# A change to a kernel

A Trainium2 kernel in Tile. Each change is traced through the code before it is run; then its result is given, and at the end why.

## The inputs

From the reference program:

~~~python
D_MODEL = 1024
BATCH = 1
SEQ = 256
DEPTH = 1
HEAD_DIM = 64
NSA_HEADS = 8
NSA_KV_GROUPS = 2
NSA_REP = NSA_HEADS // NSA_KV_GROUPS
CMP_BLOCK = 32
CMP_STRIDE = 16
CMP_HIDDEN = 128
SLC_BLOCK = 64
SLC_TOP = 16
NSA_WINDOW = 512
NSA_QBLOCK = 64
FORCE_SCORE = 1.0e4
DIL_CONFIGS = ((128, 1), (512, 4), (2048, 16))
DIL_GROUPS = 3
DIL_HEADS_PER_GROUP = 4
DIL_HEADS = DIL_GROUPS * DIL_HEADS_PER_GROUP
DIL_QBLOCK = 128
D_FF = 2816
CONV_WIDTH = 3
RMS_EPS = 1e-6
NEG_INF = -1e30
D_IN = (NSA_HEADS * HEAD_DIM + 6 * NSA_KV_GROUPS * HEAD_DIM + 3 * NSA_HEADS
        + 3 * DIL_HEADS * HEAD_DIM + 2 * D_MODEL)
kernel_name = "hybrid_nsa_dilated_gated_merge"
_drawn_inputs = setup_inputs
def setup_inputs(seed: int = 0) -> dict:
    key = jax.random.key(seed)
    ks = jax.random.split(key, 20)
    f = jnp.float32
    dh = HEAD_DIM
    def nrm(k, shape, scale):
        return jax.random.normal(k, shape, f) * scale
    return {
        "x": jax.random.normal(ks[0], (BATCH, SEQ, D_MODEL), f),
        "g_mix": 1.0 + nrm(ks[1], (DEPTH, D_MODEL), 0.01),
        "w_in": nrm(ks[2], (DEPTH, D_MODEL, D_IN), D_MODEL ** -0.5),
        "pe_cmp_k": nrm(ks[3], (DEPTH, CMP_BLOCK, dh), 0.1),
        "w_cmp_k1": nrm(ks[4], (DEPTH, CMP_BLOCK * dh, CMP_HIDDEN), (CMP_BLOCK * dh) ** -0.5),
        "w_cmp_k2": nrm(ks[5], (DEPTH, CMP_HIDDEN, dh), CMP_HIDDEN ** -0.5),
        "pe_cmp_v": nrm(ks[6], (DEPTH, CMP_BLOCK, dh), 0.1),
        "w_cmp_v1": nrm(ks[7], (DEPTH, CMP_BLOCK * dh, CMP_HIDDEN), (CMP_BLOCK * dh) ** -0.5),
        "w_cmp_v2": nrm(ks[8], (DEPTH, CMP_HIDDEN, dh), CMP_HIDDEN ** -0.5),
        "w_proj_nsa": nrm(ks[9], (DEPTH, NSA_HEADS * dh, D_MODEL), (NSA_HEADS * dh) ** -0.5),
        "w_proj_dil": nrm(ks[10], (DEPTH, DIL_HEADS_PER_GROUP * dh, D_MODEL), (DIL_HEADS_PER_GROUP * dh) ** -0.5),
        "w_out": nrm(ks[11], (DEPTH, D_MODEL, D_MODEL), D_MODEL ** -0.5),
        "g_ffn": 1.0 + nrm(ks[12], (DEPTH, D_MODEL), 0.01),
        "w_up": nrm(ks[13], (DEPTH, D_MODEL, 2 * D_FF), D_MODEL ** -0.5),
        "conv_w": nrm(ks[14], (DEPTH, CONV_WIDTH, D_FF), CONV_WIDTH ** -0.5),
        "conv_b": nrm(ks[15], (DEPTH, D_FF), 0.01),
        "w_down": nrm(ks[16], (DEPTH, D_FF, D_MODEL), D_FF ** -0.5),
        "g_final": 1.0 + nrm(ks[17], (D_MODEL,), 0.01),
    }
def setup_inputs(seed=0):
    import zlib
    import numpy as np
    out = dict(_drawn_inputs(seed))
    spreads = {}
    factors = {'g_mix': 8.0,
     'pe_cmp_k': 8.0,
     'pe_cmp_v': 9.743,
     'g_ffn': 30.866,
     'conv_b': 41.613,
     'g_final': 33.064}
    for name, (base, spread) in spreads.items():
        noise = np.random.default_rng([zlib.crc32(name.encode()), seed]).standard_normal(out[name].shape)
        drawn = base * np.exp(spread * noise) if base else spread * noise
        out[name] = __import__('jax').numpy.asarray(drawn.astype(out[name].dtype))
    for name, factor in factors.items():
        out[name] = (out[name] * factor).astype(out[name].dtype)
    return out
~~~

## The kernel

This version passes the check below. Parts that the changes do not touch are left out, as marked.

~~~python
from contextlib import ExitStack
import numpy as np
import concourse.bass as bass
import concourse.bacc as bacc
import concourse.masks as masks
import concourse.tile as tile
from concourse import mybir
from concourse.bass_utils import run_bass_kernel_spmd
F32 = mybir.dt.float32
F32R = mybir.dt.float32r
I32 = mybir.dt.int32
AF = mybir.ActivationFunctionType
OP = mybir.AluOpType
PSUM = bass.MemoryType.PSUM
S = 256
# ... lines 16 to 26 left out
SLOPE_B = [float(s) for s in (2.0 ** (-8.0 * np.arange(1, 13) / 12)).astype(np.float32)]
DIL = [((0, 0), (2, 0)), ((1, 0), (0, 1)), ((2, 1), (1, 1)), ((0, 2), (2, 2)), ((1, 2), (0, 3)), ((2, 3), (1, 3))]
INS = ["x", "g_mix", "w_in", "pe_cmp_k", "w_cmp_k1", "w_cmp_k2", "pe_cmp_v", "w_cmp_v1", "w_cmp_v2",
       "w_proj_nsa", "w_proj_dil", "w_out", "g_ffn", "w_up", "conv_w", "conv_b", "w_down", "g_final"]
def blocks(w):
# ... lines 32 to 39 left out
    for c in (1304, 2072):
        cols = [(c + (4 * g + s) * 64, c + (4 * g + s) * 64 + 64) for pair in DIL for g, s in pair]
# ... lines 42 to 46 left out
    for j in range(NF + LAG):
        if j < NF:
            b += [kc(wu, (c, c + 256)) for c in (j * 256, DFF + j * 256)]
        if j >= LAG:
            b.append(kc(wd[(j - LAG) * 256:(j - LAG + 1) * 256], (0, D)))
    return [m.reshape(128, -1) for m in b]
def small(w):
    def t(v):
        return v.reshape(-1, 128).T
    return np.concatenate([t(w["g_mix"]), t(w["g_ffn"]), t(w["conv_b"]), t(w["conv_w"]), t(w["pe_cmp_k"]),
                           t(w["pe_cmp_v"]), w["w_cmp_k2"][0], w["w_cmp_v2"][0]], axis=1)
class Unit:
    def __init__(self, n, mm, evac=None, split=None, pre=None):
        self.n, self.mm, self.evac, self.split, self.pre = n, mm, evac, split, pre
        self.raw = self.hi = self.lo = None
def build(ctx, tc, a, out):
    nc = tc.nc
    V, A, P, T = nc.vector, nc.scalar, nc.gpsimd, nc.tensor
    const = ctx.enter_context(tc.tile_pool(name="const", bufs=1))
    wraw = ctx.enter_context(tc.tile_pool(name="wraw", bufs=3))
    wsp = ctx.enter_context(tc.tile_pool(name="wsp", bufs=3))
    ps = ctx.enter_context(tc.tile_pool(name="ps", bufs=2, space=PSUM))
    ctx.enter_context(tc.manual_schedule())
    def pd(shape, tag="d"):
        return ps.tile([128] + shape, F32, name="ps_" + tag, tag=tag, bufs=1 if tag == "s" else 2)
    xT = const.tile([128, 8, S], F32, name="xT")
    sm_ = const.tile([128, 264], F32, name="small")
    ident = const.tile([128, 128], F32, name="ident")
    masks.make_identity(nc, ident)
# ... lines 76 to 84 left out
    def split_hi(u, c0=0, c1=None):
        c1 = c1 or u.n
        A.activation(u.hi[:, c0:c1], u.raw[:, c0:c1], AF.Copy)
# ... lines 88 to 110 left out
    def parts(groups, w_stationary=True, start=True, stop=True):
        banks = set()
        for (bank, po, ks) in groups:
            for (wh, wl, xh, xl) in ks:
                for x in (xh, xl):
                    l, r = (wh, x) if w_stationary else (x, wh)
                    T.matmul(po, l, r, start=start and bank not in banks, stop=False, skip_group_check=True)
                    banks.add(bank)
        for (bank, po, ks) in groups:
            for n, (wh, wl, xh, xl) in enumerate(ks):
                l, r = (wl, xh) if w_stationary else (xh, wl)
                T.matmul(po, l, r, start=False, stop=stop and n == len(ks) - 1, skip_group_check=True)
# ... lines 123 to 126 left out
    hTh = const.tile([128, 8, S], F32R, name="hTh")
    hTl = const.tile([128, 8, S], F32R, name="hTl")
# ... lines 129 to 132 left out
    def split_x(kt, g):
        A.activation(hTh[:, kt], xT[:, kt], AF.Copy, scale=g[:, kt:kt + 1])
        V.scalar_tensor_tensor(hTl[:, kt], xT[:, kt], g[:, kt:kt + 1], hTh.bitcast(F32)[:, kt],
                               op0=OP.mult, op1=OP.subtract)
    def mean_sq(acc, tag):
        p = pd([2], tag)
        for t in range(2):
            T.matmul(p[:, t:t + 1], acc[:, t * 128:(t + 1) * 128], inv_d, start=True, stop=True)
        return p
    def rstd_of(p, name):
        rs = const.tile([128, 2], F32, name=name)
        A.activation(rs, p, AF.Identity, bias=epsc)
        P.tensor_tensor(out=rs, in0=rs, in1=nhalf, op=OP.pow)
        return rs
    def rows_of(rs, name, tag):
        p = pd([S], tag)
        for t in range(2):
            T.matmul(p[:, t * 128:(t + 1) * 128], rs[:, t:t + 1].to_broadcast([128, 128]), ident,
                     start=True, stop=True)
        R = const.tile([128, S], F32, name=name)
        A.activation(R, p, AF.Copy)
# ... lines 154 to 156 left out
    st = ExitStack()
    att = st.enter_context(tc.tile_pool(name="att", bufs=1))
    qa = att.tile([128, 4, S], F32, name="qa")
    Vn = att.tile([128, 2, 280], F32, name="Vn")
    qb = att.tile([128, 6, S], F32, name="qb")
    kb = att.tile([128, 6, S], F32, name="kb")
    vb = att.tile([128, 2, 3, 256], F32, name="vb")
    QS = att.tile([128, 8, S], F32R, name="QS")
    KH = att.tile([128, 2, 2, S], F32R, name="KH")
    KL = att.tile([128, 2, S], F32R, name="KL")
    XC = att.tile([128, 4, 520], F32R, name="XC", tag="MB")
    gates = att.tile([128, 2, 24], F32, name="gates")
    oah = att.tile([128, 4, S], F32R, name="oah")
    oal = att.tile([128, 4, S], F32R, name="oal")
    obh = att.tile([128, 2, S], F32R, name="obh")
    obl = att.tile([128, 2, S], F32R, name="obl")
    rt = {}
    def mmT(u, tiles, k, xh, xl, tag="d"):
        p = pd([len(tiles), S], tag)
        wh, wl = w3(u, k)
        parts([(0, p[:, i], [(wh[:, kt, c * 128:c * 128 + 128], wl[:, kt, c * 128:c * 128 + 128], xh[:, kt], xl[:, kt])
                             for kt in range(k)]) for i, c in enumerate(tiles)])
# ... lines 179 to 181 left out
    def mm_chunks(chunks, hooks=()):
        def f(u):
            hk = dict(hooks)
            u.p = pd([2, S])
            wh, wl = w3(u, 8)
            k0 = 0
            for n in chunks:
                for q, (l, r) in enumerate(((wh, hTh), (wl, hTh), (wh, hTl))):
                    for i in range(2):
                        for kt in range(k0, k0 + n):
                            T.matmul(u.p[:, i], l[:, kt, i * 128:i * 128 + 128], r[:, kt],
                                     start=kt == 0 and i == 0 and q == 0, stop=kt == 7 and q == 2,
                                     skip_group_check=True)
# ... lines 195 to 198 left out
    def mm_nat(u, n):
        wh, wl = w3(u, 8)
        if 2 * n <= 512:
            p = pd([2, n])
            u.p = [p[:, 0], p[:, 1]]
        else:
            p = pd([2, 512], "s")
# ... lines 206 to 210 left out
    def ev_cmp(u):
        R = rt["R"]
        t = att.tile([128, 2, 2, 128], F32, name="E", tag="E", bufs=2)
        f = att.tile([128, 4, 256], F32, name="PT", tag="PT", bufs=2)
        for i in range(2):
            p = u.p[:, i].rearrange("p (s two) -> p two s", two=2)
            Rv = R.rearrange("p (s two) -> p two s", two=2)
            for g in range(2):
                for par in range(2):
                    V.tensor_tensor(out=t[par * 64:par * 64 + 64, i, g, :], in0=p[g * 64:g * 64 + 64, par],
                                    in1=Rv[g * 64:g * 64 + 64, par], op=OP.mult)
            for hf in range(2):
                P.tensor_tensor(out=f[:, 2 * i + hf].rearrange("p (c m) -> p c m", m=8),
                                in0=t[:, i].rearrange("p g (c m) -> p (g c) m", m=8),
                                in1=peT[:, None, i * 16 + hf * 8:i * 16 + hf * 8 + 8].to_broadcast([128, 32, 8]),
                                op=OP.add)
        xr["f"] = f
    def split_cmp(i):
        f = xr["f"][:, 2 * i:2 * i + 2]
        hi, lo = XC[:, 2 * i:2 * i + 2, 0:256], XC[:, 2 * i:2 * i + 2, 256:512]
        A.activation(hi, f, AF.Copy)
        P.tensor_sub(lo, f, XC.bitcast(F32)[:, 2 * i:2 * i + 2, 0:256])
    def mm_first(u):
        split_tiles(units[2])
        split_range(units[2], 0, 1120)
        ps_ = [pd([2, S]) for _ in range(2)]
        k0 = 0
        for n in CHUNKS:
            for v in range(2):
# ... lines 240 to 242 left out
                for q, (l, r) in enumerate(((wh, hTh), (wl, hTh), (wh, hTl))):
                    for i in range(2):
                        for kt in range(k0, k0 + n):
                            T.matmul(u.p[:, i], l[:, kt, i * 128:i * 128 + 128], r[:, kt],
                                     start=kt == 0 and i == 0 and q == 0, stop=kt == 7 and q == 2,
                                     skip_group_check=True)
# ... lines 249 to 252 left out
    units.append(Unit(2048, mm_first, ev_cmp))
    def ev_k(dst, lo, n=2, scale=None):
        def f(u):
            if scale is None:
                V.tensor_tensor(out=dst[:, lo:lo + n], in0=u.p, in1=bc(rt["R"], n), op=OP.mult)
            else:
                V.scalar_tensor_tensor(dst[:, lo:lo + n], u.p, scale, bc(rt["R"], n), op0=OP.mult, op1=OP.mult)
# ... lines 260 to 263 left out
    def ev_ka(u):
        k = att.tile([128, 2, S], F32, name="E", tag="E", bufs=2)
        V.tensor_tensor(out=k, in0=u.p, in1=bc(rt["R"], 2), op=OP.mult)
        for g in range(2):
            h = slice(g * 64, g * 64 + 64)
            o = slice(64 - g * 64, 128 - g * 64)
            A.activation(KH[h, g], k[h], AF.Copy)
            V.tensor_sub(KL[h], k[h], KH.bitcast(F32)[h, g])
            A.activation(KH[o, g], k[h], AF.Copy)
    units.append(Unit(2048, lambda u: None, ev_ka))
# ... lines 274 to 277 left out
    def w1_hi(u):
        for i in range(2):
            d, _, r = w1_parts(u, i)
            A.activation(d[:, :, 0], r, AF.Copy)
# ... lines 282 to 285 left out
    def mm_w1(i):
        def f(u):
            if i == 0:
                rt["ph"] = pd([2, 2, 128])
            p = rt["ph"]
            for m in range(16):
# ... lines 292 to 294 left out
                T.matmul(p[0:64, i].rearrange("p h c -> p (h c)"), x, w[:, m % 8], start=m == 0, stop=m == 15,
                         skip_group_check=True)
        return f
    def ev_v(u):
        for t in range(2):
            A.activation(Vn[:, t, :], u.p[t], AF.Copy, scale=rt["rs"][:, t:t + 1])
    def gates_of():
        A.activation(gates, Vn[:, :, 256:280], AF.Exp, scale=-1.0)
        V.tensor_scalar(gates, gates, 1.0, None, op0=OP.add)
        V.reciprocal(gates, gates)
    units.append(Unit(2240, lambda u: mm_nat(u, 280), ev_v))
    def q_parts(i):
        for g in range(2):
            h = slice(g * 64, g * 64 + 64)
            o = slice(64 - g * 64, 128 - g * 64)
            q = slice(g * 4 + 2 * i, g * 4 + 2 * i + 2)
            A.activation(QS[h, q], qa[h, 2 * i:2 * i + 2], AF.Copy)
            V.tensor_sub(QS[o, q], qa[h, 2 * i:2 * i + 2], QS.bitcast(F32)[h, q])
    units.append(Unit(2048, mm_plain, ev_k(qa, 0, scale=-0.125)))
    units.append(Unit(2048, mm_w1(0), split=(w1_hi, w1_lo)))
    units.append(Unit(2048, mm_plain, ev_k(qa, 2, scale=-0.125)))
    units.append(Unit(2048, mm_w1(1), split=(w1_hi, w1_lo)))
    for i in range(3):
        units.append(Unit(2048, mm_plain, ev_k(qb, 2 * i, scale=-0.125)))
    for i in range(3):
        units.append(Unit(2048, mm_plain, ev_k(kb, 2 * i)))
    def ev_vb(i):
        def f(u):
            for t in range(2):
                A.activation(vb[:, t, i, :], u.p[t], AF.Copy, scale=rt["rs"][:, t:t + 1])
        return f
    for i in range(3):
        units.append(Unit(2048, lambda u: mm_nat(u, 256), ev_vb(i)))
    ML = {}
    def ev_ml(i):
        def f(u):
            ab = i // 4
            if i % 4 == 0:
                ML[ab] = att.tile([128, 8, S], F32, name="ML%d" % ab, tag="MA" if ab == 0 else "MB")
            ev_k(ML[ab], 2 * (i % 4))(u)
        return f
    for i in range(8):
        units.append(Unit(2048, mm_plain, ev_ml(i)))
    mixh, mixl = [], []
    def mix_out(i, h):
        if h == 0:
            mixh.append(att.tile([128, 4, S], F32R, name="mixh", tag="E", bufs=2))
            mixl.append(att.tile([128, 4, S], F32R, name="mixl", tag="PT", bufs=2))
        hs = slice(4 * i + 2 * h, 4 * i + 2 * h + 2)
        ho = slice(2 * h, 2 * h + 2)
        m = ML[0][:, hs]
        V.tensor_tensor(out=m, in0=m, in1=ML[1][:, hs], op=OP.add)
        A.activation(mixh[i][:, ho], m, AF.Copy)
        V.tensor_sub(mixl[i][:, ho], m, mixh[i].bitcast(F32)[:, ho])
    def mm_pd(u):
        for h in range(4):
            p = mmT(u, [2 * h, 2 * h + 1], 2, obh, obl, "do"[h % 2])
            mB = ML[1][:, 2 * h:2 * h + 2]
            V.tensor_tensor(out=mB, in0=p, in1=mB, op=OP.mult)
            if h % 2:
                mix_out(0, h // 2)
    def mm_pn(i):
        def f(u):
            for h in range(2):
                p = mmT(u, [2 * h, 2 * h + 1], 4, oah, oal)
                m = ML[0][:, 4 * i + 2 * h:4 * i + 2 * h + 2]
                V.tensor_tensor(out=m, in0=p, in1=m, op=OP.mult)
# ... lines 362 to 364 left out
    units.append(Unit(2048, mm_pn(0)))
    units.append(Unit(2048, mm_pd))
    units.append(Unit(2048, mm_pn(1)))
    def mm_out(u):
        u.p = pd([2, S], "o")
        wh, wl = w3(u, 8)
        for k in range(4):
            for q, (l, r) in enumerate(((wh, mixh), (wl, mixh), (wh, mixl))):
                for i in range(2):
                    for kt in (2 * k, 2 * k + 1):
                        T.matmul(u.p[:, i], l[:, kt, i * 128:i * 128 + 128], r[kt // 4][:, kt % 4],
                                 start=kt == 0 and i == 0 and q == 0, stop=k == 3 and q == 2, skip_group_check=True)
    def ev_out(c):
        def f(u):
            x = xT[:, 2 * c:2 * c + 2]
            V.tensor_tensor(out=x, in0=x, in1=u.p, op=OP.add)
            for k in range(2):
                split_x(2 * c + k, G2)
            if c == 0:
                rt["sqs"] = att.tile([128, 4, 2, S], F32, name="sqs", tag="MA")
            sq = rt["sqs"][:, c]
            P.tensor_tensor(out=sq, in0=x, in1=x, op=OP.mult)
            if c:
                P.tensor_tensor(out=sq, in0=sq, in1=rt["sq"], op=OP.add)
            rt["sq"] = sq
            if c == 3:
                rt["acc2"] = const.tile([128, S], F32, name="acc2")
                P.tensor_tensor(out=rt["acc2"], in0=sq[:, 0], in1=sq[:, 1], op=OP.add)
        return f
    for c in range(4):
        units.append(Unit(2048, mm_out, ev_out(c)))
    ffn = {}
    def ev_u(j):
        def f(u):
            f_ = ffn["pool"]
            U = f_.tile([128, 2, S + 2], F32, name="U", tag="U", bufs=2)
            V.memset(U[:, :, 0:2], 0.0)
            V.tensor_tensor(out=U[:, :, 2:], in0=u.p, in1=bc(rt["R2"], 2), op=OP.mult)
            C = f_.tile([128, 2, S], F32, name="C", tag="C", bufs=2)
            for c in range(2):
                t = 2 * j + c
                A.activation(C[:, c], U[:, c, 2:], AF.Identity, scale=CW(2, t), bias=CB[:, t:t + 1])
            for w in (1, 0):
                for c in range(2):
                    t = 2 * j + c
                    V.scalar_tensor_tensor(C[:, c], U[:, c, w:w + S], CW(w, t), C[:, c], op0=OP.mult, op1=OP.add)
            ffn["C", j] = C
        return f
    def pre_g(j):
        def f(u):
            C = ffn["C", j]
            A.activation(C, C, AF.Gelu_apprx_tanh)
            V.tensor_tensor(out=C, in0=C, in1=bc(rt["R2"], 2), op=OP.mult)
        return f
    def ev_g(j):
        def f(u):
            f_ = ffn["pool"]
            M = f_.tile([128, 2, S], F32, name="M", tag="M", bufs=2)
            V.tensor_tensor(out=M, in0=u.p, in1=ffn["C", j], op=OP.mult)
            ffn["M", j] = M
        return f
    def post_g(j):
        def f():
            f_ = ffn["pool"]
            M = ffn["M", j]
            h = f_.tile([128, 2, S], F32R, name="ah", tag="ah", bufs=4)
            l = f_.tile([128, 2, S], F32R, name="al", tag="al", bufs=4)
            A.activation(h, M, AF.Copy)
# ... lines 433 to 442 left out
    def mm_down(j):
        def f(u):
            if j == 0:
                s2 = pd([2, 512], "s")
                ta = pd([512], "t")
                tb = pd([512], "t")
# ... lines 449 to 465 left out
    for j in range(NF + LAG):
        if j < NF:
            units.append(Unit(2048, mm_up(j, 0), ev_u(j)))
            units.append(Unit(2048, mm_up(j, 1), ev_g(j), pre=pre_g(j)))
        if j >= LAG:
            units.append(downs[j - LAG])
# ... lines 472 to 475 left out
    tabs = {}
# ... lines 477 to 483 left out
    def tables_pool2():
# ... lines 485 to 489 left out
        bi = att.tile([128, 257], I32, name="bi", tag="TB", bufs=2)
        P.iota(bi[:, 0:256], pattern=[[-1, 256]], base=256, channel_multiplier=1)
        P.iota(bi[:, 256:257], pattern=[[0, 1]], base=0, channel_multiplier=1)
        for j in range(4):
            for g in range(2):
                P.tensor_scalar(TC[:, :, j, g, :], cb, SLOPE_A[g * 4 + j], None, op0=OP.mult)
# ... lines 496 to 499 left out
        TA = att.tile([128, 8, 256], F32, name="TA", tag="MA")
        tabs.update(TC=TC, TA=TA, cb=cb, bi=bi)
    def tables_dve():
        M01 = att.tile([128, 2, 16], F32, name="M01")
        V.tensor_scalar(M01, tabs["cb"], 0.0, None, op0=OP.is_ge)
        pi = att.tile([128, 512], I32, name="pi", tag="TB", bufs=2)
        bi = tabs["bi"]
        for i, r in enumerate((4, 16)):
            V.tensor_scalar(pi[:, i * 256:i * 256 + 256], bi[:, 0:256], r - 1, None, op0=OP.bitwise_and)
        V.tensor_scalar(pen[:, 2:4].rearrange("p a b -> p (a b)"), pi, 0.0, BIG, op0=OP.is_gt, op1=OP.mult)
# ... lines 510 to 514 left out
        tabs.update(M01=M01, mg=mg)
# ... lines 516 to 518 left out
    def table(out, slope, kind):
        V.scalar_tensor_tensor(out, base, slope, pen[:, kind], op0=OP.mult, op1=OP.add)
    def nsa_tables(j):
        for h in (j, j + 4):
            table(tabs["TA"][:, h], SLOPE_A[h], 0)
    cmp_ = {}
    def cmp_sum():
        S2 = att.tile([64, 2, 128], F32, name="S2", tag="c1")
        p = rt["ph"][0:64]
        A.activation(S2, p[:, :, 0], AF.Copy)
        V.tensor_tensor(out=S2, in0=p[:, :, 1], in1=S2, op=OP.add)
        cmp_["S2"] = S2
    def cmp_fold():
        cmp_["cm"] = pd([512], "o")
        p = cmp_["cm"][:, 0:64].rearrange("p (i c) -> p i c", i=2)
        for i in range(2):
            T.matmul(p[:, i], cmp_["S2"][:, i], tabs["E2"], start=True, stop=True)
    def cmp_gelu():
        w = att.tile([128, 3, 64], F32, name="gl")
        x, y, e = w[:, 0], w[:, 1], w[:, 2]
        A.activation(x, cmp_["cm"][:, 0:64], AF.Copy)
        V.tensor_tensor(out=y, in0=x, in1=x, op=OP.mult)
        V.tensor_scalar(y, y, 0.044715, 1.0, op0=OP.mult, op1=OP.add)
        V.tensor_tensor(out=y, in0=y, in1=x, op=OP.mult)
        V.tensor_scalar(y, y, -50.0, None, op0=OP.max)
        A.activation(e, y, AF.Exp, scale=-2.0 * float(np.sqrt(2.0 / np.pi)))
        V.tensor_scalar(e, e, 1.0, None, op0=OP.add)
        V.reciprocal(e, e)
        hk = att.tile([128, 32], F32, name="hk")
        hv = att.tile([128, 4, 32], F32, name="hv")
        V.tensor_tensor(out=hk, in0=x[:, 0:32], in1=e[:, 0:32], op=OP.mult)
        V.tensor_tensor(out=hv, in0=x[:, None, 32:64].to_broadcast([128, 4, 32]),
                        in1=e[:, None, 32:64].to_broadcast([128, 4, 32]), op=OP.mult)
        cmp_["hk"], cmp_["hv"] = hk, hv
    def cmp_kv():
        p = cmp_["cm"][:, 64:224]
        for g in range(2):
            T.matmul(p[g * 64:g * 64 + 64, 0:32], w2[:, 0, :], cmp_["hk"], start=True, stop=True)
        T.matmul(p[:, 64:128], cmp_["hv"].rearrange("p r c -> p (r c)"), w2[:, 1, :], start=True, stop=True)
        cmp_["pkv"] = p
    def cmp_kv_ev():
        p = cmp_["pkv"]
        kc = cmp_["kc"]
        for g in range(2):
            V.tensor_copy(kc[g * 64:g * 64 + 64, g * 16:g * 16 + 16], p[g * 64:g * 64 + 64, g * 16:g * 16 + 16])
        vc = att.tile([128, 2, 64], F32, name="vc")
        for g in range(2):
            V.tensor_scalar(vc[:, g, :], p[:, 64:128], tabs["mg"][:, g:g + 1], None, op0=OP.mult)
        cmp_["vc"] = vc
    class Cmp:
        def qk(self):
            p = cmp_["cm"][:, 256:512].rearrange("p (t j c) -> p t j c", t=2, j=4)
            for t in range(2):
                for j in range(4):
                    T.matmul(p[:, t, j], qa[:, j, t * 128:(t + 1) * 128], cmp_["kc"], start=True, stop=True)
            self.p = p
        def sm(self):
            E = att.tile([128, 2, 8, 16], F32, name="Ec", tag="c1")
            st_ = att.tile([128, 3, 2, 8], F32, name="cst")
            mn, dn, f = st_[:, 0], st_[:, 1], st_[:, 2]
            V.tensor_tensor(out=E, in0=self.p.rearrange("p t j (g c) -> p t (j g) c", g=2),
                            in1=tabs["TC"].rearrange("p t j g c -> p t (j g) c"), op=OP.add)
            V.tensor_reduce(out=mn, in_=E, op=OP.min, axis=mybir.AxisListType.X)
            V.tensor_tensor(out=E, in0=E, in1=mn[:, :, :, None].to_broadcast([128, 2, 8, 16]), op=OP.subtract)
            A.activation(E, E, AF.Exp, scale=-1.0)
            self.E, self.dn, self.f = E, dn, f
        def sm2(self):
            E, dn, f = self.E, self.dn, self.f
            for t in range(2):
                V.tensor_tensor(out=E[:, t], in0=E[:, t], in1=tabs["M01"][:, t, None, :].to_broadcast([128, 8, 16]),
                                op=OP.mult)
            V.tensor_reduce(out=dn, in_=E, op=OP.add, axis=mybir.AxisListType.X)
            V.tensor_scalar(dn, dn, 1e-30, None, op0=OP.max)
            V.reciprocal(dn, dn)
            for t in range(2):
                V.tensor_tensor(out=f[:, t].rearrange("p (j g) -> p j g", g=2),
                                in0=dn[:, t].rearrange("p (j g) -> p j g", g=2),
                                in1=gates[:, t].rearrange("p (g j b) -> p j g b", g=2, j=4)[:, :, :, 0], op=OP.mult)
            V.tensor_tensor(out=E, in0=E, in1=f[:, :, :, None].to_broadcast([128, 2, 8, 16]), op=OP.mult)
        def tr(self):
            p = pd([S], "t")
            for t in range(2):
                T.transpose(p[:, t * 128:(t + 1) * 128], self.E[:, t].rearrange("p h c -> p (h c)"), ident)
            self.pt = p
        def te(self):
            pT = att.tile([128, S], F32, name="pcT")
            V.tensor_copy(pT, self.pt)
            cmp_["pT"] = pT
        def pv(self):
            pass
        def fin(self):
# ... lines 610 to 755 stand in the diff
    loaded = 3
    u0, u1 = units[0], units[1]
    def load_to(n):
        nonlocal loaded
        while loaded < min(n, len(units)):
            load_unit(units[loaded])
            loaded += 1
    for u in (u0, u1):
        u.raw = wraw.tile([128, UW], F32, name="raw", tag="raw")
        split_tiles(u)
    wm = att.tile([128, 512], F32, name="PT", tag="PT", bufs=2)
    V.memset(wm, 0.0)
    nc.scalar.dma_start(sm_, a["small"])
    pre = att.tile([128, 1], F32, name="pre")
    A.activation(pre, wm[:, 0:1], AF.Exp)
    pw = pd([512], "t")
    for n in (512, 512):
        T.matmul(pw[:, :n], wm[:, :128], wm[:, :n], start=True, stop=True)
    k0 = 0
    for n in CHUNKS:
        nc.sync.dma_start(xT[:, k0:k0 + n], a["xT"][:, k0:k0 + n])
        for u in (u0, u1):
            load_range(u, k0 * 256, (k0 + n) * 256)
        k0 += n
    kc0 = att.tile([128, 32], F32, name="kc0")
    V.memset(kc0, 0.0)
    cmp_["kc"] = kc0
    for i in range(4):
        V.memset(XC.bitcast(F32)[:, i, 512:520], 0.0)
    E2 = att.tile([64, 32], F32, name="E2")
    V.tensor_tensor(out=E2, in0=ident[0:64, 0:32], in1=ident[0:64, 32:64], op=OP.add)
    tabs["E2"] = E2
    tables_pool1()
    units[2].raw = wraw.tile([128, UW], F32, name="raw", tag="raw")
    for c in (0, 1120):
        load_range(units[2], c, c + 1120)
    sq1 = att.tile([128, 8, S], F32, name="sq1", tag="MA")
    k0 = 0
    for n in CHUNKS:
        for kt in range(k0, k0 + n):
            split_x(kt, G1)
        for u in (u0, u1):
            split_range(u, k0 * 256, (k0 + n) * 256)
        k0 += n
    for c in range(4):
        q = sq1[:, 2 * c:2 * c + 2]
        P.tensor_tensor(out=q, in0=xT[:, 2 * c:2 * c + 2], in1=xT[:, 2 * c:2 * c + 2], op=OP.mult)
        if c:
            P.tensor_tensor(out=q, in0=q, in1=sq1[:, 2 * c - 2:2 * c], op=OP.add)
# ... lines 805 to 813 stand in the diff
    for i, u in enumerate(units):
        load_to(i + LA)
        for it in at(i - 3):
            it.fin()
        for it in at(i - 2):
            it.te()
        for it in at(i - 1):
            it.sm()
        if i == 8:
            cmp_gelu()
        if i != 1:
            lo_of(i + 1)
        for it in at(i - 1):
            it.sm2()
        if i == 4:
            q_parts(0)
        if i == 5:
            gates_of()
        if i == 7:
# ... lines 833 to 840 stand in the diff
        if i == NFIRST:
            st.close()
            ffn["pool"] = ctx.enter_context(tc.tile_pool(name="ffn", bufs=1))
            gf = ffn["pool"].tile([128, D], F32, name="gf")
            nc.scalar.dma_start(gf, bass.AP(tensor=a["g_final"].tensor, offset=a["g_final"].offset,
                                            ap=[[0, 128], [1, D]]))
            X = ffn["pool"].tile([128, 2, D], F32, name="X")
            sq = ffn["pool"].tile([128, 512], F32, name="sq")
        if 24 <= i <= 26:
            hi_of(i + 2)
        u.mm(u)
        if i == 1:
            rt["R"] = rows_of(rt["rs"], "R", "o")
            u0.evac(u0)
        if not 24 <= i <= 26 and i:
            hi_of(i + 2)
        if i == 1:
            u1.evac(u1)
            split_cmp(0)
# ... lines 860 to 866 stand in the diff
        if i == 9:
            q_parts(1)
        if i == NFIRST + 1:
            rt["R2"] = rows_of(rt["rs2"], "R2", "o")
            units[NFIRST].evac(units[NFIRST])
        if post:
            post.pop()()
        if u.pre:
            u.pre(u)
        if u.evac and i not in (0, 1, NFIRST):
            u.evac(u)
        if u.pre:
            post.append(post_g(len([q for q in units[:i] if q.pre])))
        for it in at(i - 2):
            it.pv()
        for it in at(i - 1):
            it.tr()
        for it in at(i):
            it.qk()
        if i == 7:
# ... lines 887 to 894 stand in the diff
            p = pd([512], "o")
            for c in range(4):
                T.transpose(p[:, c * 128:c * 128 + 128], xT[:, 4 * h + c, t * 128:(t + 1) * 128], ident)
            A.activation(X[:, t, h * 512:(h + 1) * 512], p, AF.Copy)
    ss3 = const.tile([128, 5], F32, name="ss3")
    rs3 = const.tile([128, 2], F32, name="rs3")
    nss = 0
    for ch in range(2):
        for t in range(2):
            for j in (NF - 2, NF - 1):
                mm_down_part(downs[j], j, [(t, ch)])
            r = rs3[:, t:t + 1]
            w = 256 if ch and t else 512
            cols = range(ch * 512, ch * 512 + 512, w)
            for c in cols:
                xs = X[:, t, c:c + w]
                V.tensor_tensor(out=xs, in0=xs, in1=ffn["y"][t][ch][:, c % 512:c % 512 + w], op=OP.add)
            for c in cols:
                ss = ss3[:, nss:nss + 1]
                nss += 1
                xs = X[:, t, c:c + w]
                if c == 768:
                    V.tensor_tensor_reduce(out=sq[:, w:2 * w], in0=xs, in1=xs, scale=1.0 / D, scalar=0.0,
                                           op0=OP.mult, op1=OP.add, accum_out=ss)
                else:
                    A.activation(sq[:, :w], xs, AF.Square, scale=1.0 / 32, accum_out=ss)
                P.tensor_tensor(out=r, in0=r if ch else epsc, in1=ss, op=OP.add)
            if ch:
                P.tensor_tensor(out=r, in0=r, in1=nhalf[:, 0:1], op=OP.pow)
            for c in cols:
                xs = X[:, t, c:c + w]
                V.tensor_tensor(out=xs, in0=xs, in1=gf[:, c:c + w], op=OP.mult)
            if ch:
                o = out[0, t * 128:(t + 1) * 128]
                c = 384 if t else 640
                V.tensor_scalar(X[:, t, c:], X[:, t, c:], r, None, op0=OP.mult)
                nc.sync.dma_start(o[:, c:], X[:, t, c:])
                A.activation(X[:, t, :c], X[:, t, :c], AF.Copy, scale=r)
                (nc.scalar if t else nc.sync).dma_start(o[:, :c], X[:, t, :c])
def kernel(**inputs):
    nc = bacc.Bacc("TRN2", target_bir_lowering=False, num_devices=1)
    arrays, aps = {}, {}
    w = {name: np.asarray(inputs[name]) for name in INS}
    laid = {"xT": np.ascontiguousarray(w["x"][0].T.reshape(8, 128, S).transpose(1, 0, 2)),
            "small": np.ascontiguousarray(small(w)),
            "wts": np.concatenate([b.reshape(-1) for b in blocks(w)]),
            "g_final": np.ascontiguousarray(w["g_final"])}
    for name, v in laid.items():
        arrays[f"in_{name}_dram"] = v
        aps[name] = nc.dram_tensor(f"in_{name}_dram", v.shape, mybir.dt.from_np(v.dtype), kind="ExternalInput").ap()
    out = nc.dram_tensor("out_0_dram", (1, S, D), F32, kind="ExternalOutput").ap()
    with tile.TileContext(nc) as tc, ExitStack() as ctx:
        build(ctx, tc, aps, out)
    r = run_bass_kernel_spmd(nc, [arrays], core_ids=[0])
    return r.results[0]["out_0_dram"]
~~~

## The check

Each version is built for the chip and then run in the instruction-level simulator with its race detector on. The run must end, and the outputs must be finite and agree with the reference within bounds. A version can fail by a data race, a semaphore race, a deadlock, NaN or inf, wrong values, a read of memory that it has not written, or a refusal by the build. The simulator fills memory that was never written with NaN and refuses most reads of bytes that still belong to an earlier tile. Tile gives a tile its slot at its first write; tiles of one tag take their slots in the order in which the code first writes them, while other ready work may be reordered; a deadlock over slots is found when the kernel is built. The race detector takes semaphore waits and drains, with what follows from them, as order. Queue order serves between TensorE's matmuls and transposes, except in the row-tile case below; on another engine it does not order a compute instruction's write after an earlier compute instruction's read, whatever the distance. It also counts as data races, when nothing orders them, two engines on one PSUM bank and 32-partition quadrant, reads included; two matmuls from different row tiles of one tiling mode into one bank and quadrant; and two Pool instructions in which different Q7 cores both read or both write the same 16 partitions, the cores being counted from each operand's start partition. A wait on an engine's compute instruction covers its earlier compute instructions. Most reads of SBUF or PSUM bytes last written under another tensor's name are refused, padding included.

## Change 1, to the kernel above

~~~diff
--- before.py
+++ after.py
@@ -610,146 +610,160 @@
             pass
     oA, oB = {}, {}
     class Nsa:
-        def __init__(self, j, t):
-            self.j, self.t, self.nk = j, t, 128 * (t + 1)
+        def __init__(self, js, t):
+            self.js, self.t, self.nk = js, t, 128 * (t + 1)
+            self.n = 4 * len(js)
         def qk(self):
-            j, t, nk = self.j, self.t, self.nk
+            js, t, nk = self.js, self.t, self.nk
             self.s = pd([2, 512], "s")
-            o = [self.s[:, g, :2 * nk].rearrange("p (b k) -> p b k", b=2) for g in range(2)]
-            q = [QS[:, g * 4 + j, t * 128:(t + 1) * 128] for g in range(2)]
-            for g in range(2):
-                T.matmul(o[g], q[g], KH[:, g, :, :nk], start=True, stop=False)
-            for g in range(2):
-                h = slice(g * 64, g * 64 + 64)
-                T.matmul(o[g], q[g][h], KL[h, :, :nk], start=False, stop=True)
+            w = 2 * nk
+            for c, j in enumerate(js):
+                o = [self.s[:, g, c * w:c * w + w].rearrange("p (b k) -> p b k", b=2) for g in range(2)]
+                q = [QS[:, g * 4 + j, t * 128:(t + 1) * 128] for g in range(2)]
+                for g in range(2):
+                    T.matmul(o[g], q[g], KH[:, g, :, :nk], start=c == 0, stop=False, skip_group_check=True)
+                for g in range(2):
+                    h = slice(g * 64, g * 64 + 64)
+                    T.matmul(o[g], q[g][h], KL[h, :, :nk], start=False, stop=True, skip_group_check=True)
         def sm(self):
-            j, t, nk = self.j, self.t, self.nk
+            js, t, nk, n = self.js, self.t, self.nk, self.n
             E = att.tile([128, 1024], F32, name="E", tag="E", bufs=2)
-            self.E = E[:, :4 * nk].rearrange("p (a k) -> p a k", a=4)
-            st_ = att.tile([128, 12], F32, name="ast", tag="ast", bufs=2)
-            mn, dn, f = st_[:, 0:4], st_[:, 4:8], st_[:, 8:12]
-            if t == 1 and j:
-                nsa_tables(j)
-            for g in range(2):
-                for b in range(2):
-                    i = 2 * g + b
-                    V.tensor_tensor_reduce(out=self.E[:, i], in0=self.s[:, g, b * nk:(b + 1) * nk],
-                                           in1=tabs["TA"][:, g * 4 + j, 256 - nk:256], scale=1.0, scalar=3e38,
-                                           op0=OP.add, op1=OP.min, accum_out=mn[:, i:i + 1])
-            for i in range(4):
+            self.E = E[:, :n * nk].rearrange("p (a k) -> p a k", a=n)
+            st_ = att.tile([128, 24], F32, name="ast", tag="ast", bufs=2)
+            mn, dn = st_[:, 0:n], st_[:, 8:8 + n]
+            for c, j in enumerate(js):
+                if t == 1:
+                    nsa_tables(j)
+                for g in range(2):
+                    for b in range(2):
+                        i = 4 * c + 2 * g + b
+                        V.tensor_tensor_reduce(out=self.E[:, i],
+                                               in0=self.s[:, g, (2 * c + b) * nk:(2 * c + b + 1) * nk],
+                                               in1=tabs["TA"][:, g * 4 + j, 256 - nk:256], scale=1.0, scalar=3e38,
+                                               op0=OP.add, op1=OP.min, accum_out=mn[:, i:i + 1])
+            for i in range(n):
                 A.activation(self.E[:, i], self.E[:, i], AF.Exp, bias=mn[:, i:i + 1], scale=-1.0,
                              accum_out=dn[:, i:i + 1])
             self.st = st_
         def sm2(self):
-            j, t, nk = self.j, self.t, self.nk
-            dn, f = self.st[:, 4:8], self.st[:, 8:12]
+            js, t, n = self.js, self.t, self.n
+            dn, f = self.st[:, 8:8 + n], self.st[:, 16:16 + n]
             V.tensor_scalar(dn, dn, 1e-30, None, op0=OP.max)
             V.reciprocal(dn, dn)
-            gt = gates[:, t].rearrange("p (g j b) -> p g j b", g=2, j=4)[:, :, j, 1:3]
-            V.tensor_tensor(out=f.rearrange("p (g b) -> p g b", g=2), in0=dn.rearrange("p (g b) -> p g b", g=2),
-                            in1=gt, op=OP.mult)
-            for i in range(4):
+            for c, j in enumerate(js):
+                gt = gates[:, t].rearrange("p (g j b) -> p g j b", g=2, j=4)[:, :, j, 1:3]
+                V.tensor_tensor(out=f[:, 4 * c:4 * c + 4].rearrange("p (g b) -> p g b", g=2),
+                                in0=dn[:, 4 * c:4 * c + 4].rearrange("p (g b) -> p g b", g=2), in1=gt, op=OP.mult)
+            for i in range(n):
                 V.tensor_scalar(self.E[:, i], self.E[:, i], f[:, i:i + 1], None, op0=OP.mult)
         def tr(self):
-            n = self.nk // 128
+            self.sl = [(c, k, b, g) for c in range(len(self.js)) for k in range(self.nk // 128)
+                       for b in range(2) for g in range(2)]
             self.pt = []
-            sl = [(g, b, k) for k in range(n) for b in range(2) for g in range(2)]
-            for q in range(n):
+            for q in range(2):
                 p = pd([4, 128], "t")
-                for i, (g, b, k) in enumerate(sl[4 * q:4 * q + 4]):
-                    T.transpose(p[:, i], self.E[:, 2 * g + b, k * 128:(k + 1) * 128], ident)
+                for i, (c, k, b, g) in enumerate(self.sl[4 * q:4 * q + 4]):
+                    T.transpose(p[:, i], self.E[:, 4 * c + 2 * g + b, k * 128:(k + 1) * 128], ident)
                 self.pt.append(p)
         def te(self):
-            n = self.nk // 128
             self.PT = att.tile([128, 8, 128], F32, name="PT", tag="PT", bufs=2)
-            for q in range(n):
-                if q == 0:
-                    A.activation(self.PT[:, 0:4], self.pt[0], AF.Copy)
-                else:
-                    V.tensor_copy(self.PT[:, 4:8], self.pt[1])
+            A.activation(self.PT[:, 0:4], self.pt[0], AF.Copy)
+            V.tensor_copy(self.PT[:, 4:8], self.pt[1])
         def pv(self):
-            j, t = self.j, self.t
+            js, t = self.js, self.t
             if t == 1:
-                oA[j] = pd([S], "o")
-            n = self.nk // 128
-            i = 0
-            for k in range(n):
-                for b in range(2):
-                    for g in range(2):
-                        T.matmul(oA[j][g * 64:g * 64 + 64, t * 128:(t + 1) * 128],
-                                 Vn[:, k, b * 128 + g * 64:b * 128 + g * 64 + 64], self.PT[:, i],
-                                 start=t == 1 and i < 2, stop=False, skip_group_check=True)
-                        i += 1
-            if t == 0 and j:
-                cmp_pv(j)
+                oA[js[0]] = pd([S], "o")
+            for i, (c, k, b, g) in enumerate(self.sl):
+                T.matmul(oA[js[c]][g * 64:g * 64 + 64, t * 128:(t + 1) * 128],
+                         Vn[:, k, b * 128 + g * 64:b * 128 + g * 64 + 64], self.PT[:, i],
+                         start=t == 1 and i < 2, stop=False, skip_group_check=True)
+            if t == 0:
+                for j in js:
+                    T.matmul(oA[j], cmp_["vc"][j * 32:j * 32 + 32].rearrange("p g d -> p (g d)"),
+                             cmp_["pT"][j * 32:j * 32 + 32, :], start=False, stop=True, skip_group_check=True,
+                             tile_position=(j * 32, 0))
         def fin(self):
-            if self.t == 0 and self.j:
-                nsa_out(self.j)
-    def cmp_pv(j):
-        T.matmul(oA[j], cmp_["vc"][j * 32:j * 32 + 32].rearrange("p g d -> p (g d)"),
-                 cmp_["pT"][j * 32:j * 32 + 32, :], start=False, stop=True, skip_group_check=True,
-                 tile_position=(j * 32, 0))
-    def nsa_out(j):
-        A.activation(oah[:, j], oA[j], AF.Copy)
-        V.tensor_sub(oal[:, j], oA[j], oah.bitcast(F32)[:, j])
+            if self.t == 0:
+                for j in self.js:
+                    A.activation(oah[:, j], oA[j], AF.Copy)
+                    V.tensor_sub(oal[:, j], oA[j], oah.bitcast(F32)[:, j])
+    GRP = [(0, 1, 2), (2, 0, 1)]
     class Dil:
-        def __init__(self, s, t):
-            self.s, self.t, self.nk = s, t, 128 * (t + 1)
+        def __init__(self, ss, t):
+            self.ss, self.t, self.nk = ss, t, 128 * (t + 1)
         def qk(self):
-            s, t, nk = self.s, self.t, self.nk
-            pf = pd([2, 512], "s")
-            self.ps = pf.rearrange("p b c -> p (b c)")[:, :768].rearrange("p (g k) -> p g k", g=3)[:, :, :nk]
-            for g in (0, 2, 1):
-                i = [(g, s) in pair for pair in DIL].index(True)
-                h = DIL[i].index((g, s)) * 64
-                T.matmul(self.ps[:, g], qb[h:h + 64, i, t * 128:(t + 1) * 128], kb[h:h + 64, i, :nk],
+            ss, t, nk = self.ss, self.t, self.nk
+            pf = pd([2, 512], "s").rearrange("p b c -> p (b c)")
+            self.ps = [pf[:, 0:768].rearrange("p (g k) -> p g k", g=3)[:, :, :nk]]
+            if t == 0:
+                self.ps.append(pf[:, 256:1024].rearrange("p (g k) -> p g k", g=3)[:, :, 128:])
+            todo = []
+            for c, s in enumerate(ss):
+                for q, g in enumerate(GRP[s % 2]):
+                    i = [(g, s) in pair for pair in DIL].index(True)
+                    todo.append((i, DIL[i].index((g, s)), c, q))
+            if t == 0:
+                todo.sort()
+            else:
+                todo = [todo[q] for q in (0, 2, 1)]
+            for i, up, c, q in todo:
+                h = up * 64
+                T.matmul(self.ps[c][:, q], qb[h:h + 64, i, t * 128:(t + 1) * 128], kb[h:h + 64, i, :nk],
                          start=True, stop=True)
         def sm(self):
-            s, t, nk = self.s, self.t, self.nk
+            ss, t, nk = self.ss, self.t, self.nk
             E = att.tile([128, 1024], F32, name="E", tag="E", bufs=2)
-            self.E = E[:, :3 * nk].rearrange("p (g k) -> p g k", g=3)
-            st_ = att.tile([128, 12], F32, name="ast", tag="ast", bufs=2)
-            mn, dn = st_[:, 0:1], st_[:, 4:5]
-            if t == 1:
-                tabs["TB"] = att.tile([128, 3, 256], F32, name="TB", tag="TB", bufs=2)
-                for g in range(3):
-                    table(tabs["TB"][:, g], SLOPE_B[g * 4 + s], g + 1)
-            V.tensor_tensor_reduce(out=self.E, in0=self.ps, in1=tabs["TB"][:, :, 256 - nk:256], scale=1.0,
-                                   scalar=3e38, op0=OP.add, op1=OP.min, accum_out=mn)
-            A.activation(self.E, self.E, AF.Exp, bias=mn, scale=-1.0, accum_out=dn)
-            self.dn = dn
+            self.E = E[:, :3 * len(ss) * nk].rearrange("p (c g k) -> p c g k", c=len(ss), g=3)
+            st_ = att.tile([128, 24], F32, name="ast", tag="ast", bufs=2)
+            self.dn = st_[:, 8:8 + len(ss)]
+            for c, s in enumerate(ss):
+                mn = st_[:, c:c + 1]
+                if t == 1:
+                    tabs["TB", s] = att.tile([128, 3, 256], F32, name="TB", tag="TB", bufs=2)
+                    for q, g in enumerate(GRP[s % 2]):
+                        table(tabs["TB", s][:, q], SLOPE_B[g * 4 + s], g + 1)
+                V.tensor_tensor_reduce(out=self.E[:, c], in0=self.ps[c], in1=tabs["TB", s][:, :, 256 - nk:256],
+                                       scale=1.0, scalar=3e38, op0=OP.add, op1=OP.min, accum_out=mn)
+                A.activation(self.E[:, c], self.E[:, c], AF.Exp, bias=mn, scale=-1.0, accum_out=self.dn[:, c:c + 1])
         def sm2(self):
             dn = self.dn
             V.tensor_scalar(dn, dn, 1e-30, None, op0=OP.max)
             V.reciprocal(dn, dn)
-            V.tensor_scalar(self.E, self.E, dn, None, op0=OP.mult)
+            for c in range(len(self.ss)):
+                V.tensor_scalar(self.E[:, c], self.E[:, c], dn[:, c:c + 1], None, op0=OP.mult)
         def tr(self):
-            n = self.nk // 128
-            self.sl = [(g, k) for k in range(n) for g in range(3)]
+            self.sl = [(c, k, q) for k in range(self.nk // 128) for q in range(3) for c in range(len(self.ss))]
             self.pt = []
-            for i in range(0, len(self.sl), 4):
+            for i in range(0, 6, 4):
                 p = pd([4, 128], "t")
-                for q, (g, k) in enumerate(self.sl[i:i + 4]):
-                    T.transpose(p[:, q], self.E[:, g, k * 128:(k + 1) * 128], ident)
+                for n, (c, k, q) in enumerate(self.sl[i:i + 4]):
+                    T.transpose(p[:, n], self.E[:, c, q, k * 128:(k + 1) * 128], ident)
                 self.pt.append(p)
         def te(self):
             self.PT = att.tile([128, 8, 128], F32, name="PT", tag="PT", bufs=2)
-            n = len(self.sl)
-            A.activation(self.PT[:, 0:min(4, n)], self.pt[0][:, :min(4, n)], AF.Copy)
-            if n > 4:
-                V.tensor_copy(self.PT[:, 4:n], self.pt[1][:, :n - 4])
+            A.activation(self.PT[:, 0:4], self.pt[0], AF.Copy)
+            V.tensor_copy(self.PT[:, 4:6], self.pt[1][:, :2])
         def pv(self):
-            s, t = self.s, self.t
-            if s % 2 == 0 and t == 1:
-                oB[s // 2] = pd([S], "o")
-            o = oB[s // 2]
-            h = slice((s % 2) * 64, (s % 2) * 64 + 64)
-            for i, (g, k) in enumerate(self.sl):
-                T.matmul(o[h, t * 128:(t + 1) * 128], vb[:, k, g, s * 64:s * 64 + 64], self.PT[:, i],
-                         start=i == 0, stop=i == len(self.sl) - 1, skip_group_check=True)
+            ss, t = self.ss, self.t
+            mine = {s: [(self.PT[:, i], k, GRP[s % 2][q]) for i, (c, k, q) in enumerate(self.sl) if ss[c] == s]
+                    for s in ss}
+            if t == 1:
+                if ss[0] % 2 == 0:
+                    oB["held"] = mine
+                    return
+                mine = {**oB["held"], **mine}
+                oB[ss[0] // 2] = pd([S], "o")
+            o = oB[ss[0] // 2]
+            n = 3 * (t + 1)
+            for i in range(n):
+                for s, sl in mine.items():
+                    pt, k, g = sl[i]
+                    h = slice((s % 2) * 64, (s % 2) * 64 + 64)
+                    T.matmul(o[h, t * 128:(t + 1) * 128], vb[:, k, g, s * 64:s * 64 + 64], pt,
+                             start=i == 0, stop=i == n - 1, skip_group_check=True)
         def fin(self):
-            if self.s % 2 and self.t == 0:
-                j = self.s // 2
+            if self.t == 0:
+                j = self.ss[0] // 2
                 A.activation(obh[:, j], oB[j], AF.Copy)
                 V.tensor_sub(obl[:, j], oB[j], obh.bitcast(F32)[:, j])
     LA = 5
@@ -805,9 +819,9 @@
     rt["acc1"] = sq1[:, 0]
     P.tensor_tensor(out=rt["acc1"], in0=sq1[:, 6], in1=sq1[:, 7], op=OP.add)
     items = {9: [Cmp()]}
-    seq = [Nsa(j, t) for j in range(4) for t in (1, 0)] + [Dil(s, t) for s in range(4) for t in (1, 0)]
+    seq = [c(h, t) for c in (Nsa, Dil) for q in (0, 2) for h, t in (((q,), 1), ((q + 1,), 1), ((q, q + 1), 0))]
     for n, it in enumerate(seq):
-        items.setdefault(6 + n, []).append(it)
+        items.setdefault(10 + n, []).append(it)
     def at(i):
         return items.get(i, [])
     post = []
@@ -833,8 +847,6 @@
             cmp_sum()
         if i == 9:
             cmp_kv_ev()
-        if i == 12:
-            nsa_out(0)
         if i in (23, 24):
             m = ML[i - 23]
             A.activation(m, m, AF.Sigmoid)
@@ -860,7 +872,6 @@
             split_cmp(1)
         if i == 4:
             tables_pool2()
-            nsa_tables(0)
         if i == 8:
             tables_dve()
             tables_pool3()
@@ -887,8 +898,6 @@
             cmp_fold()
         if i == 8:
             cmp_kv()
-        if i == 11:
-            cmp_pv(0)
         if i - NFIRST in (4, 5, 6, 9):
             q = min(i - NFIRST - 4, 3)
             t, h = q // 2, q % 2
~~~

### Trace

1. Hunks in order.
- Nsa: takes a tuple `js`; t=0 packs two heads into one "s" tile; "ast" grows to 24 columns; `nsa_tables(j)` runs for every j in `sm`; `cmp_pv` and `nsa_out` move into `pv` and `fin` of the t=0 item.
- Dil: takes `ss`; `GRP` permutes groups; two views of "s"; `tabs["TB", s]` on tag "TB" (bufs=2); the even t=1 item holds its `PT` for the odd one; `oB` on tag "o" (bufs=2).
- `seq`: 12 items, from index 10.
- Removed: `nsa_out(0)`, `nsa_tables(0)`, `cmp_pv(0)`.

2. Schedule. Item at n: qk at n, sm/sm2/tr at n+1, te/pv at n+2, fin at n+3. N0t1=10, N1t1=11, N01t0=12, N2t1=13, N3t1=14, N23t0=15, D0t1=16, D1t1=17, D01t0=18, D2t1=19, D3t1=20, D23t0=21. The old sequence ran 6..21, so the end is the same: last fin at 24. Unit count: 0,1 first, 2 v, 3-6 qa/w1, 7-9 qb, 10-12 kb, 13-15 vb, 16-23 ML, 24 `mm_pn(0)`. `Cmp` at 9: te at 11, so `cmp_["pT"]` exists before the first t=0 pv at 14; `vc` comes at 9. `q_parts(1)` at 9 precedes qk at 10.

3. Tag "MA" (bufs=1): `TA` then `ML0`, written at the evac of unit 16. Last reader of `TA` is N23t0.sm, at the top of iteration 16, before that evac. `TA` is first written at 11 by `nsa_tables(0)`; `sq1` is long finished. All eight heads of `TA` are written by t=1 items (11, 12, 14, 15) before the t=0 reads (13, 16).

4. Tag "o", two slots. `cm` is allocated by `cmp_fold` at 7 and last read by Cmp.sm at 10. oA0 at 12, oA1 at 13 (slot of `cm`, free). Both are finished by pv at 14 and read by fin at the top of 15. oA2 is first written at the end of 15, oA3 at 16, fin at top of 18. D0t1.pv at 18 returns; oB0 at 19, t=0 pv at 20, fin 21; oB1 at 22, pv 23, fin 24. Never more than two live.

5. Nsa.qk, t=0: nk=128, w=256; c=0 writes columns 0:256 of bank g with `start=True`, clearing the bank's bits; KL adds. c=1 writes 256:512 with `start=False`; by the Trainium skill, "PSUM — Partial Sum Buffer", such a matmul overwrites where the bit is clear, so the first write lands clean and KL adds. sm reads `(2*c+b)*nk`, matching. `mn`, `dn`, `f` are 0:8, 8:16, 16:24, disjoint.

6. Row tiles in Nsa.qk, t=0. Order: full g0 (bank 0), full g1 (bank 1), KL rows 0:64 (bank 0), KL rows 64:128 (bank 1), then again for c=1. In 64-row mode bank 0 only ever gets row tile 0 and bank 1 row tile 64. No same-mode pair from different row tiles shares a bank.

7. Nsa.pv. t=1: sl has 8 entries (k 0..1), i=0,1 are g=0,1 with start, on quadrants 0-1 and 2-3. t=0: 8 entries over c; columns 0:128 have clear bits, so b=0 overwrites and b=1 adds. The cmp matmuls use row tiles j*32 into oA[j]: j=0 and j=1 are different row tiles but different live tiles, hence different banks. oA2 reuses oA0's slot only after fin's reads, which wait on the PE.

8. Dil.qk, t=1. g sits at columns q*256: q0, q1 in bank 0, q2 in bank 1. From `DIL`: s=0: g0 up0, g1 up0, g2 up1; GRP[0]=(0,1,2) gives q0,q1 rows 0:64 in bank 0, q2 rows 64:128 in bank 1. s=1: g2 up0, g0 up1, g1 up1; GRP[1]=(2,0,1) gives q0=g2 (up0) and q1=g0 (up1).

9. Does s=1, t=1 put two row tiles in one bank? `self.ps = [pf[:, 0:768].rearrange(..., g=3)[:, :, :nk]]` with nk=256: q0 is columns 0:256, q1 is 256:512, both bank 0 (512 fp32). For D1t1, c=0 and `self.ps[0]` is used. `todo` before reorder: q0: (g2,s1) in DIL[2] index 0, h=0; q1: (g0,s1) in DIL[1] index 1, h=64; q2: (g1,s1) in DIL[2] index 1, h=64. After `[todo[q] for q in (0, 2, 1)]`: matmul A rows 0:64 to bank 0; matmul B rows 64:128 to bank 1; matmul C rows 64:128 to bank 0. A and C are K=64, M=128 matmuls from row tiles 0 and 64, writing all four quadrants of bank 0.

10. Step 8 misread s=0; rechecked: DIL[0]=((0,0),(2,0)) gives g0 up0, g2 up1; DIL[1]=((1,0),(0,1)) gives g1 up0. So it stands: s=0 is clean. The passing code with order g (0,2,1) for s=1 had g0 (up1, bank 0), g2 (up0, bank 1), g1 (up1, bank 0): bank 0 held one row tile only. The new permutation breaks that: bank 0 holds up0 and up1.

11. What orders A and C? They write disjoint columns of one tile, on one engine, with only B between them. C's inputs `qb[:, 1]`, `kb[:, 1]` were written by iteration 10, so no wait of C covers A. The check grants queue order between TensorE instructions except across row tiles, and the Trainium skill, "PSUM — Partial Sum Buffer", says different row tiles cannot use one bank at once and software must synchronise them. No printed line adds such a wait. This occurs at iteration 17, and again at 20 for s=3 (g2 up0 in DIL[5], g0 up1 in DIL[4]).

12. t=0 qk for comparison. `ps[0]` q at 0,256,512 (+128); `ps[1]` q at 384, 640, 896 (+128). s=0: up0 bank 0, up0 bank 0, up1 bank 1. s=1: q0=g2 up0 at 384 bank 0, q1, q2 up1 in bank 1. Clean; columns disjoint. GRP[1] suits the shifted view `ps[1]`, not `ps[0]` at t=1.

13. Remaining places. "PT" (bufs=2): D0's PT written at 18, D1's at 19, both read at the end of 19, D01's written at top of 20 in D0's slot after those reads. "TB": TB0 at 17, TB1 at 18, both read at 19, TB2 at 20; `bi` and `pi` are read at 8. Dil.te reads pt[0] whole (4 written) and pt[1][:, :2]. Dil.pv: s parity selects quadrant pairs, t=0 start clears only bits while t=1 data stays complete; `vb` index g matches GRP. SBUF growth is 64 bytes a partition.

14. Weighing. Slots, values and initialisation close. The one fault is step 9-11: two matmuls of row tiles 0 and 64 into bank 0 of "s" in D1t1.qk, present on every schedule. The build should succeed, and the race detector is expected to report a PSUM bank conflict at iteration 17.

Verdict before the run: it fails with a data race (chance of passing: 10 in 100).

### Result

The version failed with a data race.

~~~text
PsumBankConflict: PSUM bank conflict (core 0): PE WRITE(ps_s_1615) and the earlier PE WRITE(ps_s_1615) both use PSUM bank 6, partitions 0-31, and nothing orders them: the earlier instruction is PE instruction #963 and engine PE is only synchronized with PE instructions through #898. PSUM collision: two Tensor Engine matmuls from different row tiles (stationary operands at SBUF partitions 0 and 64, tiling mode 64x128) write the same PSUM bank quadrant (partitions 0-127 and 0-127) without ordering. The PE array runs different row tiles of one tiling mode concurrently; on trn2 this is NRT error 1004 (PSUM_COLLISION) at 4 or more fp32 columns per matmul and silently wrong sums at 1-2 columns.
Prior Instruction I-1616 :  PE Matmult out=[dt.float32@ps_s_1615_set:[[1024, 128], [1, 256]]] in=[dt.float32@kb_88_set+512:[[1536, 64], [1, 256]], dt.float32@qb_87_set+640:[[1536, 64], [1, 128]]] start_tensor_calc=True stop_tensor_calc=True tile_size=(64, 128) tile_position=(0, 0) 
Current Instruction I-1618 :  PE Matmult out=[dt.float32@ps_s_1615_set+256:[[1024, 128], [1, 256]]] in=[dt.float32@kb_88_set+98560:[[1536, 64], [1, 256]], dt.float32@qb_87_set+98688:[[1536, 64], [1, 128]]] start_tensor_calc=True stop_tensor_calc=True tile_size=(64, 128) tile_position=(64, 0)  update:S[PE_49]+=3
~~~

## Trying a fix

Steps 8 to 11 found this fault. I-1616 is their matmul A (g2, stationary rows from 0, column 0) and I-1618 their matmul C (g0, rows from 64, column 256); both write PSUM bank 6 of ps_s_1615. D3t1 repeats it. Odd heads need the view shifted by 256.

~~~diff
--- before.py
+++ after.py
@@ -695,5 +695,6 @@
             ss, t, nk = self.ss, self.t, self.nk
             pf = pd([2, 512], "s").rearrange("p b c -> p (b c)")
-            self.ps = [pf[:, 0:768].rearrange("p (g k) -> p g k", g=3)[:, :, :nk]]
+            lo = 256 * ((t * ss[0]) % 2)
+            self.ps = [pf[:, lo:lo + 768].rearrange("p (g k) -> p g k", g=3)[:, :, :nk]]
             if t == 0:
                 self.ps.append(pf[:, 256:1024].rearrange("p (g k) -> p g k", g=3)[:, :, 128:])
~~~

For odd heads at t=1, g2 from row 0 fills columns 256:512 of the first bank, and g0 and g1 from row 64 fill the second. Even heads and t=0 keep lo at 0, already clean. sm reads the same view and GRP order is unchanged, so values hold, with no space added. Left over is a later fault that this one hid, in held PT tiles, table slots or left-out lines; the recount of slots found none. Chance of passing: 86 in 100.

The patched version passed the check.

The run confirms that the shifted view removes the conflict in the simulator, for `s=1` and for `s=3`; the patched version was not run on a chip. It cures the fault by layout: no wait is added, and the packing, the held `PT` and the schedule all stay. It gives up nothing of the change. The `t == 0` views needed no mending. The pass does not prove the left-out lines on every schedule.

## Why change 1 failed

The deciding rule is in the message and in the Trainium skill, "PSUM — Partial Sum Buffer", which agree: different row tiles of one tiling mode may not write one bank and quadrant unsynchronised.

In the passing kernel the column position followed `g`, so for `s=1` and `s=3` the first bank held groups 0 and 1, both from rows 64:128. That layout protected these lines, with no wait needed.

A chip could be harmed (not run), if the two matmuls overlap in time: the skill page gives error 1004 from 4 fp32 columns per matmul, and these write 256.

The trace in hindsight. Steps 9 and 11 decided it and named the exact pair; the trace's "bank 0" is the tile's first bank, the message's bank 6. Step 10 opens with a false remark, "Step 8 misread s=0": step 8 had g0 up0, g1 up0, g2 up1, which `DIL` confirms.

The second occurrence, `s=3` at iteration 20, is not reached by the message, and the patched version removes it too.

Step 4's "slot of `cm`" was a guess at allocation. The patched version keeps the code of steps 3 to 7 and 13, which supports those steps in the simulator only.

To carry over. When a change permutes or moves the PSUM columns of matmuls that use row tiles (here of 64 rows), list the row tile, the bank (512 fp32 columns) and the quadrants of every matmul for each case (here each `s` and each `t`). Where two row tiles of one tiling mode write one bank and quadrant, a wait or an explicit drain must stand between them or the layout must change.
